# Rebalancing the decay computation, state update, z projection and work pacing of the hybrid SSD block

A Trainium2 kernel in Tile, reviewed for correctness before it was run.

## The reference

~~~python
import jax, jax.numpy as jnp
from jax import lax
import numpy as np
D_MODEL = 1024
BATCH = 1
SEQ = 1024
DEPTH = 1
CHUNK = 64
EPS = 1e-6
SSD_EXPAND = 2
SSD_INNER = SSD_EXPAND * D_MODEL
SSD_HEAD_DIM = 64
SSD_HEADS = SSD_INNER // SSD_HEAD_DIM
SSD_GROUPS = 4
SSD_HPG = SSD_HEADS // SSD_GROUPS
SSD_STATE = 128
SSD_CONV = 4
SSD_XBC = SSD_INNER + 2 * SSD_GROUPS * SSD_STATE
SCONV_DIM = D_MODEL
SCONV_K = 3
FFN_HIDDEN = ((8 * D_MODEL + 767) // 768) * 256
IN_SIZES = (SSD_INNER, SSD_XBC, SSD_HEADS, SCONV_DIM, SCONV_DIM, SCONV_DIM, D_MODEL, D_MODEL)
IN_DIM = sum(IN_SIZES)
IN_SPLITS = tuple(int(v) for v in np.cumsum(IN_SIZES)[:-1])
kernel_name = 'hybrid_ssd_shortconv_gated_block'
def rmsnorm(x, w):
    x32 = x.astype(jnp.float32)
    y = x32 * lax.rsqrt(jnp.mean(x32 * x32, axis=-1, keepdims=True) + EPS)
    return (y * w.astype(jnp.float32)).astype(x.dtype)
def causal_depthwise_conv(x, w):
    k = w.shape[0]
    return lax.conv_general_dilated(
        x, w[:, None, :].astype(x.dtype), window_strides=(1,), padding=[(k - 1, 0)],
        dimension_numbers=('NWC', 'WIO', 'NWC'), feature_group_count=x.shape[-1])
def ssd_chunked_scan(x, dt, a, bm, cm):
    bsz, seqlen = x.shape[0], x.shape[1]
    nc = seqlen // CHUNK
    def to_chunks(t):
        return jnp.moveaxis(t.reshape((bsz, nc, CHUNK) + t.shape[2:]), 1, 0)
    causal = jnp.tril(jnp.ones((CHUNK, CHUNK), dtype=bool))[None, :, :, None, None]
    def step(state, inp):
        xc, dtc, bc, cc = inp
        acum = jnp.cumsum(dtc * a, axis=1)
        seg = acum[:, :, None] - acum[:, None, :]
        decay = jnp.exp(jnp.where(causal, seg, -jnp.inf))
        cb = jnp.einsum('blgn,bsgn->blsg', cc, bc)
        xdt = xc * dtc[..., None]
        scores = cb[..., None] * decay
        y_diag = jnp.einsum('blsgr,bsgrp->blgrp', scores, xdt)
        y_off = jnp.einsum('blgn,bgrpn->blgrp', cc, state) * jnp.exp(acum)[..., None]
        to_end = jnp.exp(acum[:, -1:] - acum)
        new_state = (state * jnp.exp(acum[:, -1])[..., None, None]
                     + jnp.einsum('bsgn,bsgr,bsgrp->bgrpn', bc, to_end, xdt))
        return new_state, y_diag + y_off
    state0 = jnp.zeros((bsz, SSD_GROUPS, SSD_HPG, SSD_HEAD_DIM, SSD_STATE), jnp.float32)
    _, ys = lax.scan(step, state0, (to_chunks(x), to_chunks(dt), to_chunks(bm), to_chunks(cm)))
    return jnp.moveaxis(ys, 0, 1).reshape(x.shape)
def hybrid_mixer(h, w_in, ssd_conv_w, ssd_conv_b, dt_bias, a_log, d_skip, ssd_norm_w,
                 w_ssd_proj, sconv_w, w_sconv_proj, w_o):
    bsz, seqlen, _ = h.shape
    u = h @ w_in
    z, xbc, dt_raw, s_b, s_c, s_x, g_a, g_b = jnp.split(u, IN_SPLITS, axis=-1)
    xbc = jax.nn.silu(causal_depthwise_conv(xbc, ssd_conv_w) + ssd_conv_b)
    xs, bm, cm = jnp.split(xbc, (SSD_INNER, SSD_INNER + SSD_GROUPS * SSD_STATE), axis=-1)
    xs32 = xs.astype(jnp.float32).reshape(bsz, seqlen, SSD_GROUPS, SSD_HPG, SSD_HEAD_DIM)
    dt = jax.nn.softplus(dt_raw.astype(jnp.float32) + dt_bias.astype(jnp.float32))
    dt = dt.reshape(bsz, seqlen, SSD_GROUPS, SSD_HPG)
    a = -jnp.exp(a_log.astype(jnp.float32)).reshape(SSD_GROUPS, SSD_HPG)
    bm32 = bm.astype(jnp.float32).reshape(bsz, seqlen, SSD_GROUPS, SSD_STATE)
    cm32 = cm.astype(jnp.float32).reshape(bsz, seqlen, SSD_GROUPS, SSD_STATE)
    y = ssd_chunked_scan(xs32, dt, a, bm32, cm32)
    y = y + d_skip.astype(jnp.float32).reshape(SSD_GROUPS, SSD_HPG)[..., None] * xs32
    y = y.reshape(bsz, seqlen, SSD_INNER) * jax.nn.silu(z.astype(jnp.float32))
    yg = y.reshape(bsz, seqlen, SSD_GROUPS, SSD_INNER // SSD_GROUPS)
    yg = yg * lax.rsqrt(jnp.mean(yg * yg, axis=-1, keepdims=True) + EPS)
    y = (yg.reshape(bsz, seqlen, SSD_INNER) * ssd_norm_w.astype(jnp.float32)).astype(h.dtype)
    branch_a = y @ w_ssd_proj
    v = causal_depthwise_conv(s_c * s_x, sconv_w)
    branch_b = (s_b * v) @ w_sconv_proj
    merged = jax.nn.sigmoid(g_a) * branch_a + jax.nn.sigmoid(g_b) * branch_b
    return merged @ w_o
def swiglu(h, w_gate, w_up, w_down):
    return (jax.nn.silu(h @ w_gate) * (h @ w_up)) @ w_down
def setup_inputs(seed: int = 0) -> dict:
    key = jax.random.key(seed)
    ks = jax.random.split(key, 20)
    f32 = jnp.float32
    def nrm(k, shape, scale):
        return jax.random.normal(k, shape, f32) * scale
    x = jax.random.normal(ks[0], (BATCH, SEQ, D_MODEL), f32)
    dt_init = jnp.exp(jax.random.uniform(ks[5], (DEPTH, SSD_HEADS), f32, np.log(1e-3), np.log(1e-1)))
    dt_bias = dt_init + jnp.log(-jnp.expm1(-dt_init))
    return {
        'x': x,
        'norm_mix_w': 1.0 + nrm(ks[1], (DEPTH, D_MODEL), 0.05),
        'w_in': nrm(ks[2], (DEPTH, D_MODEL, IN_DIM), D_MODEL ** -0.5),
        'ssd_conv_w': nrm(ks[3], (DEPTH, SSD_CONV, SSD_XBC), SSD_CONV ** -0.5),
        'ssd_conv_b': nrm(ks[4], (DEPTH, SSD_XBC), 0.01),
        'dt_bias': dt_bias,
        'a_log': jnp.log(jax.random.uniform(ks[6], (DEPTH, SSD_HEADS), f32, 1.0, 16.0)),
        'd_skip': 1.0 + nrm(ks[7], (DEPTH, SSD_HEADS), 0.1),
        'ssd_norm_w': 1.0 + nrm(ks[8], (DEPTH, SSD_INNER), 0.05),
        'w_ssd_proj': nrm(ks[9], (DEPTH, SSD_INNER, D_MODEL), SSD_INNER ** -0.5),
        'sconv_w': nrm(ks[10], (DEPTH, SCONV_K, SCONV_DIM), SCONV_K ** -0.5),
        'w_sconv_proj': nrm(ks[11], (DEPTH, SCONV_DIM, D_MODEL), SCONV_DIM ** -0.5),
        'w_o': nrm(ks[12], (DEPTH, D_MODEL, D_MODEL), D_MODEL ** -0.5),
        'norm_ffn_w': 1.0 + nrm(ks[13], (DEPTH, D_MODEL), 0.05),
        'w_gate': nrm(ks[14], (DEPTH, D_MODEL, FFN_HIDDEN), D_MODEL ** -0.5),
        'w_up': nrm(ks[15], (DEPTH, D_MODEL, FFN_HIDDEN), D_MODEL ** -0.5),
        'w_down': nrm(ks[16], (DEPTH, FFN_HIDDEN, D_MODEL), FFN_HIDDEN ** -0.5),
        'final_norm_w': 1.0 + nrm(ks[17], (D_MODEL,), 0.05),
    }
def reference(x, norm_mix_w, w_in, ssd_conv_w, ssd_conv_b, dt_bias, a_log, d_skip, ssd_norm_w,
              w_ssd_proj, sconv_w, w_sconv_proj, w_o, norm_ffn_w, w_gate, w_up, w_down,
              final_norm_w):
    h = x
    for i in range(DEPTH):
        h = h + hybrid_mixer(rmsnorm(h, norm_mix_w[i]), w_in[i], ssd_conv_w[i], ssd_conv_b[i],
                             dt_bias[i], a_log[i], d_skip[i], ssd_norm_w[i], w_ssd_proj[i],
                             sconv_w[i], w_sconv_proj[i], w_o[i])
        h = h + swiglu(rmsnorm(h, norm_ffn_w[i]), w_gate[i], w_up[i], w_down[i])
    return rmsnorm(h, final_norm_w)
_drawn_inputs = setup_inputs
def setup_inputs(seed=0):
    import zlib
    import numpy as np
    out = dict(_drawn_inputs(seed))
    spreads = {}
    factors = {'ssd_conv_b': 8.0}
    for name, (base, spread) in spreads.items():
        noise = np.random.default_rng([zlib.crc32(name.encode()), seed]).standard_normal(out[name].shape)
        drawn = base * np.exp(spread * noise) if base else spread * noise
        out[name] = __import__('jax').numpy.asarray(drawn.astype(out[name].dtype))
    for name, factor in factors.items():
        out[name] = (out[name] * factor).astype(out[name].dtype)
    return out
~~~

## The kernel before

This version passed the check below.

Parts that the change does not touch are left out, as marked.

~~~python
from contextlib import ExitStack
import concourse.bass as bass
import concourse.tile as tile
from concourse import mybir
from concourse._compat import with_exitstack
from concourse.masks import make_identity, make_upper_triangular
F32 = mybir.dt.float32
F32R = mybir.dt.float32r
AF = mybir.ActivationFunctionType
ALU = mybir.AluOpType
P = 128
S = 1024
D = 1024
KT = D // P
NT = S // P
G = 4
HPG = 8
H = G * HPG
NS = 128
INNER = 2048
XBC0 = INNER
B0 = XBC0 + INNER
# ... lines 23 to 29 left out
FH = 2816
FT = FH // P
EPS = 1e-6
NPAGES = 47
@with_exitstack
def hybrid_block(ctx: ExitStack, tc: tile.TileContext, x, nmw, w_in, cw, cb, dtb, alog, dsk, snw,
                 wssd, scw, wsc, wo, nfw, wg, wu, wd, fnw, out):
    nc = tc.nc
    ET = mybir.EngineType
# ... lines 39 to 41 left out
    cp = ctx.enter_context(tc.tile_pool(name="cp", bufs=1))
    pp = ctx.enter_context(tc.tile_pool(name="pp", bufs=NPAGES))
    sp = ctx.enter_context(tc.tile_pool(name="sp", bufs=2))
    sm = ctx.enter_context(tc.tile_pool(name="sm", bufs=8, space=bass.MemoryType.PSUM))
    dr = ctx.enter_context(tc.tile_pool(name="dr", bufs=1, space=bass.MemoryType.DRAM))
# ... lines 47 to 50 left out
    def page(s, shape=(P, 1024), dt=F32):
        return pp.tile(list(shape), dt, tag="pg", name=nm(s))
    def bank(s):
        return sm.tile([P, 512], F32, tag="sm", name=nm(s))
    HB = (P, 2, 512)
    def split(src, s, shape, neg=False):
        hi = page(s + "h", shape, F32R)
        lo = page(s + "l", shape, F32R)
# ... lines 59 to 69 left out
    ident = cp.tile([P, P], F32, name="ident")
    make_identity(nc, ident)
    caus = cp.tile([P, P], F32, name="caus")
    make_upper_triangular(nc, caus, val=1.0, diag=True)
    ones = cp.tile([P, 1], F32, name="ones")
    nc.vector.memset(ones, 1.0)
    epst = cp.tile([P, 1], F32, name="epst")
    nc.vector.memset(epst, EPS)
    def rstd_of(ssq, n, s):
        shp = list(ssq.shape)
        v = sp.tile(shp, F32, tag="rv", name=nm(s + "v"))
        nc.vector.tensor_scalar(v, ssq, 1.0 / n, EPS, op0=ALU.mult, op1=ALU.add)
        r = sp.tile(shp, F32, tag="rr", name=nm(s + "r"))
        nc.scalar.activation(r, v, AF.Sqrt)
        nc.vector.reciprocal(r, r)
        q = sp.tile(shp, F32, tag="rq", name=nm(s + "q"))
# ... lines 86 to 99 left out
    def rows_acc(src, s):
        return src, [], sp.tile([P, len(src)], F32, tag="ssq", name=nm(s + "ss"))
    def rows_sq(src, s, engs="aaaa"):
        acc = rows_acc(src, s)
        for e in engs:
            rows_sq_on(e, acc, s)
        return acc
    def rows_scale(src, xn, ssq, act=(), parts=1):
        r = rstd_of(ssq, D, "n")
        for c in range(parts):
# ... lines 110 to 130 left out
    class Slab:
        def __init__(self, src, shape, s="w"):
            self.src, self.shape, self.s = src, shape, s
            self.st = self.hl = None
        def load(self):
            if self.st is None:
                self.st = page(self.s + "s", self.shape)
                nc.sync.dma_start(self.st, self.src)
        def split(self):
            if self.hl is None:
                self.load()
                self.hl = split(self.st, self.s, self.shape)
                self.st = None
            return self.hl
    def wslab(w, c0, cols=P, r0=0):
        return Slab(w[r0:r0 + D, c0:c0 + cols].rearrange("(k p) f -> p k f", p=P), (P, KT, cols))
    def wrows(w, r0, n, c0, cols):
        return Slab(w[r0:r0 + n * P, c0:c0 + cols].rearrange("(k p) f -> p k f", p=P), (P, n, cols))
    side = []
    def pump(n=1):
        for _ in range(n):
            while side:
# ... lines 153 to 155 left out
                except StopIteration:
                    side.pop(0)
    def drain():
        while side:
            pump()
    aux = []
    def pump_aux():
        while aux:
# ... lines 164 to 166 left out
            except StopIteration:
                aux.pop(0)
    LD, LS = 3, 1
    def run(jobs):
        slabs = [j[0] for j in jobs]
        for i, (slab, pe, ev) in enumerate(jobs):
            slab.split()
            for k in range(i + 1, min(i + 1 + LS, len(slabs))):
                slabs[k].split()
            for k in range(i + 1, min(i + 1 + LD, len(slabs))):
                slabs[k].load()
            wh, wl = slab.hl
            slab.hl = None
            ev(pe(wh, wl))
            del wh, wl
    def every(gen):
        for _ in gen:
            pass
    xt = [page("x") for _ in range(NT)]
    wdt_s = sp.tile([P, KT * H], F32, tag="eb", bufs=3, name="wdts").rearrange("p (k h) -> p k h", h=H)
    warm = cp.tile([P, 1], F32, name="warm")
    nc.scalar.activation(warm, epst, AF.Sqrt)
    for i in range(4):
        nc.sync.dma_start(xt[i], x[i * P:(i + 1) * P, :])
    consts = page("c")
    ra, rb = consts[0:96, 0:P], consts[0:80, P:2 * P]
    nc.gpsimd.dma_start(ra, cw[0].rearrange("k (i p) -> (k i) p", p=P))
    nc.gpsimd.dma_start(rb[0:8, :], nmw.rearrange("o (i p) -> (o i) p", p=P))
    nc.gpsimd.dma_start(rb[8:16, :], nfw.rearrange("o (i p) -> (o i) p", p=P))
    nc.gpsimd.dma_start(rb[16:40, :], cb.rearrange("o (i p) -> (o i) p", p=P))
    nc.gpsimd.dma_start(rb[40:56, :], snw.rearrange("o (i p) -> (o i) p", p=P))
    nc.gpsimd.dma_start(rb[56:80, :], scw[0].rearrange("k (i p) -> (k i) p", p=P))
    def more_loads():
        for i in range(4, NT):
            nc.sync.dma_start(xt[i], x[i * P:(i + 1) * P, :])
    d2 = cp.tile([16, 2], F32, name="d2")
    dtbc = cp.tile([H, 1], F32, name="dtbc")
    al = cp.tile([P, 1], F32, name="al")
# ... lines 205 to 209 left out
    rd = sp.tile([P, 512], F32, tag="st", name="rd")[:16, 0:P].rearrange("a (b c) -> a b c", c=64)
    cols = cp.tile([P, 192], F32, name="cols")
# ... lines 212 to 218 left out
    ac_d = dr.tile([NT, H, P], F32, name="ac_d")
    e_d = dr.tile([NT, H, P], F32, name="e_d")
    xbc_g = [dr.tile([6 * P, S], F32, name=f"xbc_g{i}") for i in range(G)]
    z_g = [dr.tile([512, S], F32, name=f"z_g{i}") for i in range(G)]
    z_d = [z_g[i // 4][i % 4 * P:i % 4 * P + P, :] for i in range(16)]
    b12_d = dr.tile([2, P, 2, 512], F32, name="b12_d")
    y_g = [dr.tile([512, S], F32, name=f"y_g{i}") for i in range(G)]
    v_g = [dr.tile([512, S], F32, name=f"v_g{i}") for i in range(2)]
    xbc_d = [xbc_g[i // 4][(2 + i % 4) * P:(3 + i % 4) * P, :] for i in range(16)] + \
        [xbc_g[i % 4][i // 4 % 2 * P:i // 4 % 2 * P + P, :] for i in range(16, 24)]
    v_d = [v_g[i // 4][i % 4 * P:i % 4 * P + P, :] for i in range(KT)]
    ga_a, gb_a = dr.tile([D, S], F32, name="ga_a"), dr.tile([D, S], F32, name="gb_a")
    ga_d = [ga_a[i * P:i * P + P, :] for i in range(KT)]
    gb_d = [gb_a[i * P:i * P + P, :] for i in range(KT)]
    rs_d = [dr.tile([4, P], F32, name=f"rs_d{i}") for i in range(2 * G)]
    dtt = cp.tile([P, NT, H], F32, name="dtt")
    wdt = cp.tile([P, NT, H], F32, name="wdt")
    pac = cp.tile([P, NT, H], F32, name="pac")
    V = nc.vector
    def time_steps(ps):
        a = cp.tile([P, 1], F32, name="a")
        nc.scalar.activation(a, al, AF.Exp)
        V.tensor_scalar_mul(a, a, -1.0)
        t1, t2 = page("ts", (P, 4, 256)), page("ts", (P, 4, 256))
        u, e, r, q, ac = t1[:, 0], t1[:, 1], t1[:, 2], t1[:, 3], t2[:, 0]
        raw = page("tr", (H, S))
        for hf in range(2):
            nc.scalar.activation(raw[:, hf * 512:hf * 512 + 512], ps[hf][:H], AF.Identity, bias=dtbc)
        for i in range(4):
            nc.sync.dma_start(u[32 * i:32 * i + 32, :], raw[:, i * 256:i * 256 + 256])
        nc.gpsimd.memset(ac, 1.0)
        nc.gpsimd.memset(ac.rearrange("h (c l) -> h c l", l=P)[:, :, 0:1], 0.0)
        def rest():
            yield
            yield
            yield
            V.scalar_tensor_tensor(e, u, -1.0, u, op0=ALU.mult, op1=ALU.max)
            nc.scalar.activation(e, e, AF.Exp, scale=-1.0)
            yield
            V.tensor_scalar_add(r, e, 2.0)
# ... lines 259 to 264 left out
            for n in (15, 13, 11, 9, 7, 5, 3):
                V.scalar_tensor_tensor(r, r, 2.0 / n, q, op0=ALU.add, op1=ALU.mult)
                if n in (11, 5):
                    yield
            V.scalar_tensor_tensor(r, r, 2.0, e, op0=ALU.add, op1=ALU.mult)
            V.scalar_tensor_tensor(u, u, 0.0, r, op0=ALU.max, op1=ALU.add)
            yield
            V.tensor_scalar_mul(e, u, a)
            V.tensor_tensor_scan(q, ac, e, 0.0, op0=ALU.mult, op1=ALU.add)
            yield
            def keep(d, t):
                for i in range(4):
                    nc.sync.dma_start(d[2 * i:2 * i + 2].rearrange("c h l -> h c l"),
                                      t[32 * i:32 * i + 32, :].rearrange("h (c l) -> h c l", l=P))
            keep(ac_d, q)
            q3 = q.rearrange("h (c l) -> h c l", l=P)
            r3 = r.rearrange("h (c l) -> h c l", l=P)
            V.tensor_sub(r3, q3[:, :, P - 1:P].to_broadcast([P, 2, P]), q3)
            yield
            nc.scalar.activation(r, r, AF.Exp)
            nc.scalar.activation(e, q, AF.Exp)
            keep(e_d, e)
            yield
            V.tensor_mul(r, r, u)
            yield
            for src, dst in ((u, dtt), (q, pac), (r, wdt)):
                pt = bank("tt")
                for c in range(2):
                    nc.tensor.transpose(pt[:, c * P:(c + 1) * P], src[:, c * P:(c + 1) * P], ident)
                for c in range(2):
                    nc.scalar.activation(dst.rearrange("p (q c) h -> p c q h", c=2)[:, c],
                                         pt[:, c * P:(c + 1) * P].rearrange("p (q h) -> p q h", h=H), AF.Copy)
            yield
        side.append(rest())
    halves, norms, kept = {}, [], {}
    def want(i, part):
        if i < 2 * G:
            g, o = i // 2, i % 2 * 512
            if part < 2:
                t = page("bc", (P, 4, 256))
                src = xbc_g[g][0:512, o + part * 256:o + part * 256 + 256]
            else:
                t = page("x1", HB)
                src = xbc_g[g][512:768, o:o + 512]
            nc.sync.dma_start(t, src.rearrange("(j p) l -> p j l", p=P))
            halves[i, part] = t
    items = [(g, c) for g in range(G) for c in range(NT)]
    bufs, cur = {}, {}
    def prep(j):
        g, c = items[j]
        ab = bufs[j] = page("ab", (P, HPG, P))
        nc.sync.dma_start(ab.rearrange("p h l -> p (h l)"),
                          ac_d[c, g * HPG:g * HPG + HPG].rearrange("h l -> (h l)").partition_broadcast(P))
    def prep_eb(j):
        g, c = items[j]
        if c > 0:
            eb = bufs["e", j] = sp.tile([P, 4, P], F32, tag="eb", bufs=3, name=nm("eb"))
            for i in range(2):
                nc.sync.dma_start(eb[64 * i:64 * i + 64, :, :],
                                  e_d[c, g * HPG:g * HPG + HPG].rearrange("(r j) l -> j r l", j=2)[i].partition_broadcast(64))
    def prep2(j):
        g, c = items[j]
        ab = bufs[j]
        if 0 < c < NT - 1:
            bufs["c", j] = cd = sp.tile([P, HPG], F32, tag=f"cd{j % 2}", name=nm("cd"))
            nc.scalar.activation(cd, ab[:, :, P - 1], AF.Exp)
        for h in range(HPG):
            nc.scalar.activation(ab[:, h, :], ab[:, h, :], AF.Relu, scale=-1.0,
                                 bias=pac[:, c, g * HPG + h:g * HPG + h + 1])
        nc.scalar.activation(ab, ab, AF.Exp, scale=-1.0)
    def sources(j):
        c = items[j][1]
        t, x1 = cur[j // 4]["bc"][c % 4 // 2], cur[j // 4]["x1"]
        cs, ch = slice(c % 2 * P, c % 2 * P + P), slice(c % 4 * P, c % 4 * P + P)
        return t[:, 0, cs], t[:, 1, cs], [t[:, 2, cs], t[:, 3, cs], x1[:, 0, ch], x1[:, 1, ch]]
    def part1(j):
        g, c = items[j]
        hs = slice(g * HPG, (g + 1) * HPG)
        if c % 4 == 0:
            cur[j // 4] = {"bc": {0: halves.pop((j // 4, 0))}, "x1": halves.pop((j // 4, 2)),
                           "y": [page("y", HB) for _ in range(2)]}
            want(j // 4, 1)
        if c % 4 == 2:
            cur[j // 4]["bc"][1] = halves.pop((j // 4, 1))
            want(j // 4 + 1, 0)
        if c % 4 == 3:
            want(j // 4 + 1, 2)
        bt, ct, xs = sources(j)
        last = c == NT - 1
        if j + 2 < len(items):
            prep(j + 2)
# ... lines 356 to 362 left out
        px3 = pxt.rearrange("p (h d) -> p h d", d=64)
        xx = page("xx", (P, 2, HPG, 64))
        ops = None
        if not last:
            bh = sp.tile([P, P], F32R, tag="bh", name=nm("bh"))
            nc.scalar.activation(bh, pcb[:, P:2 * P], AF.Copy)
            V.tensor_mul(xx[:, 1], px3, wdt[:, c, hs].unsqueeze(2).to_broadcast([P, HPG, 64]))
            xw = page("xw", (P, 2, HPG * 64), F32R)
            xwf = xx[:, 1].rearrange("p h d -> p (h d)")
            nc.scalar.activation(xw[:, 0], xwf, AF.Copy)
        V.tensor_mul(xx[:, 0], px3, dtt[:, c, hs].unsqueeze(2).to_broadcast([P, HPG, 64]))
        cbm = sp.tile([P, P], F32, tag="cbm", name=nm("cbm"))
        V.tensor_mul(cbm, pcb[:, 0:P], caus)
        if not last:
            bl = sp.tile([P, P], F32R, tag="bl", name=nm("bl"))
            V.tensor_sub(bl, pcb[:, P:2 * P], bh.bitcast(F32))
        ab = bufs.pop(j)
        V.tensor_mul(ab, ab, cbm.unsqueeze(1).to_broadcast([P, HPG, P]))
        if not last:
            V.tensor_sub(xw[:, 1], xwf, xw[:, 0].bitcast(F32))
            ops = bh, bl, xw
        y = cur[j // 4]["y"]
        for r in range(4):
            nc.scalar.activation(y[r // 2][:, r % 2, c % 4 * P:c % 4 * P + P], xs[r], AF.Copy, scale=dkc(4 * g + r))
        if j + 1 < len(items):
            prep2(j + 1)
        bufs["p", j] = xx, ops, ab
    def part2(j):
        g, c = items[j]
        last = c == NT - 1
        ct = sources(j)[1]
        xx, ops, ab = bufs.pop(("p", j))
        t = xx[:, 1].rearrange("p h d -> p (h d)")
        y = [p[:, :, c % 4 * P:c % 4 * P + P] for p in cur[j // 4]["y"]]
        state = cur.get("state")
        if not last:
            ns = sp.tile([P, HPG * 64], F32, tag="st", name=nm("st"))
            if c > 0:
                V.tensor_mul(ns.rearrange("p (h d) -> p h d", d=64), state.rearrange("p (h d) -> p h d", d=64),
                             bufs.pop(("c", j)).unsqueeze(2).to_broadcast([P, HPG, 64]))
        if c > 0:
            poff = bank("poff")
            for r in range(4):
                nc.tensor.matmul(poff[:, r * P:(r + 1) * P], state[:, r * P:(r + 1) * P], ct, start=True, stop=True)
            V.tensor_mul(t, poff, bufs.pop(("e", j)).rearrange("p r l -> p (r l)"))
        if not last:
            bh, bl, xw = ops
            pst = bank("pst")
            mm3(pst, bh, bl, xw[:, 0], xw[:, 1], True, True)
            if c == 0:
                nc.scalar.activation(ns, pst, AF.Copy)
            else:
                V.tensor_add(ns, ns, pst)
            cur["state"] = ns
        pdg = bank("pdg")
        for r in range(4):
            for i in range(2):
                nc.tensor.matmul(pdg[64 * i:64 * i + 64, r * P:(r + 1) * P], xx[:, 0, 2 * r + i, :],
                                 ab[:, 2 * r + i, :], start=True, stop=True)
        if c > 0:
            V.tensor_add(t, t, pdg)
        for i in range(2):
            o = slice(i * 2 * P, i * 2 * P + 2 * P)
            src = (t if c > 0 else pdg)[:, o].rearrange("p (r l) -> p r l", l=P)
            V.tensor_add(y[i], y[i], src)
        if c % 4 == 3:
            norms.append(norm(g, c // 4, *cur.pop(j // 4)["y"]))
        if j + 2 < len(items):
            prep_eb(j + 2)
    def norm(g, hf, y0, y1):
        ys, o = (y0, y1), slice(hf * 512, hf * 512 + 512)
        for i in range(2):
            z = page("z", HB)
            nc.sync.dma_start(z, z_g[g][256 * i:256 * i + 256, o].rearrange("(r p) l -> p r l", p=P))
            if i == 0:
                zs = z
# ... lines 439 to 461 left out
        rst = sp.tile([4, P], F32, tag="rst", name=nm("rst"))
# ... lines 463 to 513 left out
    def conv_silu(i):
# ... lines 515 to 527 left out
        return f
    def silu_z(i):
        def f(u):
            nc.scalar.activation(u, u, AF.Silu)
# ... lines 532 to 554 left out
    def conv_sb(j):
# ... lines 556 to 562 left out
        return f
    def gate_raw(dst):
        hold = []
        def f(ps, hf):
            if hf == 0:
                hold.append(page("gt"))
# ... lines 569 to 572 left out
    NEG_A, NEG_B = (1, 3, 4, 5, 7), (1, 2, 4, 6, 7)
    A_OF = {1: "A11", 2: "A12", 3: "S4", 4: "A22", 5: "S1", 6: "S2", 7: "S3"}
    B_OF = {1: "B11", 2: "B21", 3: "B22", 4: "T4", 5: "T1", 6: "T2", 7: "T3"}
    ORDER = (1, 2, 6, 5, 7, 3, 4)
# ... lines 577 to 602 left out
    def weight_forms(s, kind, kh):
        return {f"{kind}{i}": dr.tile([kh * P, 576], F32, name=f"{s}_d{i}")[:, 0:512] for i in range(1, 5)}
    FU = FT // 2
# ... lines 606 to 690 left out
    T = {}
# ... lines 692 to 699 left out
    class Pair:
# ... lines 701 to 704 left out
        def sums(self, what):
            y, x = self.y.st, self.x.st
            if what == "S3":
                V.tensor_sub(y, y, x)
            elif what == "S2":
                self.s2 = page("s2", (P, 4, P))
                V.tensor_sub(self.s2, x[:, 4:8], y[:, 0:4])
            elif what == "S1":
                V.tensor_add(x[:, 0:4], x[:, 0:4], x[:, 4:8])
            elif what == "S4":
                V.tensor_add(y[:, 4:8], y[:, 0:4], y[:, 4:8])
        def source(self, what):
            return {"A1": lambda: self.y.st, "S4": lambda: self.y.st, "S2": lambda: self.s2,
                    "S1": lambda: self.x.st[:, 0:4], "A2": lambda: self.x.st[:, 4:8]}[what]()
        def hi(self, what):
            if what in ("A1", "S4"):
                t = [page("wh", (P, KT, P), F32R), page("wl", (P, KT, P), F32R)]
            else:
                p = page("wk", (P, 2, 4, P), F32R)
                t = [p[:, 0], p[:, 1]]
            self.hl[what] = t
            nc.scalar.activation(t[0], self.source(what), AF.Copy)
        def lo(self, what):
            h, l = self.hl.pop(what)
            V.tensor_sub(l, self.source(what), h.bitcast(F32))
            if what in ("A1", "S4"):
# ... lines 731 to 734 left out
        def pe(self, n):
            ah, al = self.ops.pop(n)
            if n == 1:
                self.b = bank("pb")
# ... lines 739 to 741 left out
            for k in range(4):
                bh, bl = half_b(B_OF[n], k)
                mmc(o, ah[:, k], al[:, k], bh, bl, k == 0 and n in (1, 2, 5), k == 3 and n in (2, 3, 4))
        def ev(self, n):
            lo, hi = slice(0, 512), slice(512, 1024)
            if n == 1:
                self.u1 = page("u")
                nc.scalar.activation(self.u1[:, lo], self.b, AF.Copy)
            elif n == 2:
                V.tensor_add(self.u1[:, lo], self.u1[:, lo], self.d)
            elif n == 6:
                nc.scalar.activation(self.u1[:, hi], self.b, AF.Copy)
            elif n == 5:
                self.u2 = page("u")
                nc.scalar.activation(self.u2[:, hi], self.d, AF.Copy)
            elif n == 7:
                V.tensor_add(self.u2[:, hi], self.u2[:, hi], self.b)
            elif n == 3:
                V.tensor_add(self.u1[:, hi], self.u1[:, hi], self.d)
                side.append(self.done[0](self.u1))
                self.u1 = self.d = None
            else:
                nc.scalar.activation(self.u2[:, lo], self.b, AF.Copy)
                side.append(self.done[1](self.u2))
                self.u2 = self.b = None
    z_pairs = [Pair(i * P, (silu_z(i), silu_z(i + 1))) for i in range(0, 12, 2)]
    x_pairs = [Pair(XBC0 + i * P, (conv_silu(i), conv_silu(i + 1))) for g in range(G)
               for i in (4 * g, 4 * g + 2)]
    bc_pairs = [Pair(XBC0 + i * P, (conv_silu(i), conv_silu(i + 1))) for i in (16, 18, 20, 22)]
    sc_pairs = [Pair(c0 + j * P, (f(j), f(j + 1))) for j in (0, 2, 4, 6)
                for c0, f in ((SC0, conv_sc), (SX0, conv_sx), (SB0, conv_sb))]
    first = z_pairs[:3]
    rest_p = []
    conv_p = [bc_pairs[0], bc_pairs[2], x_pairs[0], x_pairs[1], x_pairs[2], x_pairs[3], bc_pairs[1], bc_pairs[3]] + \
        x_pairs[4:]
    free_p = sc_pairs + z_pairs[3:]
    while conv_p or free_p:
        if conv_p:
            rest_p.append(conv_p.pop(0))
        if free_p:
            rest_p.append(free_p.pop(0))
    pairs = first + rest_p
    NF = len(first)
    slots = [(p, n) for n in (1, 2, 5, 6, 7, 3, 4) for p in first] + \
        [(p, n) for p in rest_p for n in ORDER]
    STAGES = {1: ((2, "A1", 3), (0, "A1", 2)), 2: (), 6: ((1, "S3", 3), (1, "S2", 3), (2, "S2", 3), (0, "S2", 2)),
# ... lines 788 to 790 left out
    for i, (p, n) in enumerate(slots):
        for stage, what, d in STAGES[n]:
            if p not in first or what not in ("S3", "A1"):
                when.setdefault(i - d, []).append((stage, i, p, what))
        if p in first and n == 5:
            when.setdefault(i - 4, []).append((1, i, p, "S3"))
    def make(i):
        for stage, _, p, what in sorted(when.pop(i, []), key=lambda e: e[:2]):
            (p.lo, p.sums, p.hi)[stage](what)
    loaded = [0]
    def load_pairs(n):
        while loaded[0] < min(n, len(pairs)):
            pairs[loaded[0]].y.load()
            pairs[loaded[0]].x.load()
            loaded[0] += 1
    def slot(i):
        p, n = slots[i]
        p.pe(n)
        p.ev(n)
    z_held = []
    def z_raw(i):
        def f(ps, hf):
            if hf == 0:
                z_held.append((i, page("gt")))
            nc.scalar.activation(z_held[-1][1][:, hf * 512:hf * 512 + 512], ps, AF.Copy)
            if hf and len(z_held) == 2:
                for k, t in z_held:
                    nc.scalar.activation(t, t, AF.Silu)
                    nc.scalar.dma_start(z_d[k], t)
                z_held.clear()
        return f
    direct = [(wslab(w_in, i * P), z_raw(i)) for i in range(12, 16)]
    for j in range(KT):
        direct += [(wslab(w_in, GA0 + j * P), gate_raw(ga_d[j])), (wslab(w_in, GB0 + j * P), gate_raw(gb_d[j]))]
    scan_steps = scans()
    turn, SCAN_STEPS = [0, 0], 2 * G * NT + 1
    def pump_scan(n=1):
        for _ in range(n):
            next(scan_steps, None)
    def direct_hi(slab):
        slab.load()
        slab.hl = page("wh", slab.shape, F32R), page("wl", slab.shape, F32R)
        nc.scalar.activation(slab.hl[0], slab.st, AF.Copy)
    def direct_lo(slab):
        V.tensor_sub(slab.hl[1], slab.st, slab.hl[0].bitcast(F32))
        slab.st = None
    def direct_tile(i):
        slab, ev = direct[i]
        wh, wl = slab.hl
        slab.hl = None
        for hf in range(2):
            ps = bank("pr")
            for k in range(KT):
                bh, bl = half_b(f"B{k // 4 + 1}{hf + 1}", k % 4)
                mm3(ps, wh[:, k, :], wl[:, k, :], bh, bl, k == 0, k == KT - 1)
                turn[0] += 1
                due = turn[0] * SCAN_STEPS // (len(direct) * 2 * KT - 4)
                if due > turn[1]:
                    turn[1] = due
                    pump_scan()
                if k % 8 == 5:
                    pump_aux()
                if i + 1 < len(direct) and (hf, k) == (0, 1):
                    direct_hi(direct[i + 1][0])
                if i + 1 < len(direct) and (hf, k) == (0, 7):
                    direct_lo(direct[i + 1][0])
                if i + 2 < len(direct) and (hf, k) == (0, 2):
                    direct[i + 2][0].load()
            ev(ps, hf)
    TO = {1: (0, 0), 2: (0, 0), 6: (0, 1), 5: (1, 1), 7: (1, 1), 3: (0, 1), 4: (1, 0)}
    class Merge:
# ... lines 862 to 864 left out
        def first(self, c):
# ... lines 866 to 869 left out
            if c.k == 0:
                self.g[i, j] = [page("gt", HB) for _ in range(2)]
                for m in range(2):
                    cols_of(self.gd[512 * i + 256 * m:512 * i + 256 * m + 256, :], j, 2)(self.g[i, j][m])
# ... lines 874 to 876 left out
        def ev(self, n, m, o):
            i, j = TO[n]
            if n in (1, 6, 5) and m == 0:
                self.c[i, j] = [page("mc", HB) for _ in range(2)]
            if n == 4:
                t = self.g[i, j][m // 2]
                V.scalar_tensor_tensor(t[:, m % 2, :], t[:, m % 2, :], -1.0, o, op0=ALU.mult, op1=ALU.mult)
                self.c[i, j] = self.g[i, j]
            else:
                t = self.c[i, j][m // 2][:, m % 2, :]
                if n in (1, 6, 5):
                    nc.scalar.activation(t, o, AF.Copy, scale=1.0 if i == j else -1.0)
                else:
                    (V.tensor_add if i == j else V.tensor_sub)(t, t, o)
            if m == 3 and n in (2, 7, 3, 4):
                side.append(self.gated(n, i, j))
        def gated(self, n, i, j):
            if n == 4:
                yield
            for p in range(2):
                t = self.c[i, j][p]
                if n != 4:
                    V.tensor_mul(t, t, self.g[i, j][p])
                if self.plus is not None:
                    V.tensor_add(t, t, self.plus[i, j][p])
                yield
            del self.g[i, j]
            if self.plus is not None:
                yield from self.sums(n)
        def sums(self, n):
# ... lines 907 to 925 left out
    my = Merge(ga_a, mv.c)
    def a_raw(w, at):
        return lambda f, k, n: blk(w, at(int(f[2]) - 1, k), n, int(f[1]) - 1)
    def fa_v(f, k, n):
# ... lines 930 to 942 left out
    A_IN_C = {"A11": (0, 0), "A12": (1, 0), "A22": (1, 1)}
# ... lines 944 to 949 left out
    sq1 = cp.tile([P, NT, 2], F32, name="sq1")
# ... lines 951 to 964 left out
    def h1_rows(half, act):
        ts = range(4 * half, 4 * half + 4)
        s = sp.tile([P, 4], F32, tag="ssq", name=nm("hss"))
# ... lines 968 to 977 left out
    h1_d = [dr.tile([P, D], F32, name=f"h1_d{i}") for i in range(NT)]
    u_d = [dr.tile([P, FU, 512], F32, name=f"u_d{i}") for i in range(7)]
    U_AT = {"A11": 0, "A12": 1, "A22": 2, "S1": 3, "S2": 4, "S3": 5, "S4": 6}
    def ffn_phase():
        T = {}
        nfn = cp.tile([P, KT], F32, name="nfn")
# ... lines 984 to 1023 left out
        def unit(u):
            raw, opd, cur = {}, {}, {}
            MADE = {"A11": ("A11", None), "A12": ("A12", None), "A22": ("A22", None), "S1": ("A21", "A22"),
# ... lines 1027 to 1058 left out
            def ev(n):
# ... lines 1060 to 1070 left out
                elif n == 6:
                    cur["c12"] = page("c", HB)
                    for m in range(2):
                        nc.scalar.activation(cur["c12"][:, m, :], b[m], AF.Copy, scale=-1.0)
                elif n == 5:
                    c = cur["c22"] = page("c", HB)
                    for m in range(2):
                        nc.scalar.activation(c[:, m, :], d[m], AF.Copy)
                elif n == 7:
                    c = cur.pop("c22")
                    for m in range(2):
                        V.tensor_add(c[:, m, :], c[:, m, :], b[m])
                    gated(c, cur["ub"][:, 0, :])
                elif n == 3:
                    c = cur.pop("c12")
                    for m in range(2):
                        V.tensor_sub(c[:, m, :], c[:, m, :], d[m])
                    gated(c, cur["ua"][:, 1, :])
                else:
                    g = page("sg", (P, 512))
                    nc.scalar.activation(g, b[0], AF.Silu)
                    V.tensor_mul(cur["ub"][:, 1, :], b[1], g)
                    ua, ub = cur["ua"], cur["ub"]
                    cur.clear()
                    def sums():
                        us, ut = page("us", HB), page("ut", HB)
# ... lines 1097 to 1104 left out
                        for name, t in (("A11", a11), ("A12", a12), ("A22", a22), ("S1", s1), ("S2", s2), ("S3", s3),
                                        ("S4", s4)):
                            nc.sync.dma_start(u_d[U_AT[name]][:, u, :], t)
                        yield
                    later.append(sums())
            return [(lambda n=n: prep(n), lambda n=n: pe(n), lambda n=n: ev(n)) for n in ORDER], load
        units = [unit(u) for u in range(FU)]
        steps = [s for st, _ in units for s in st]
        loads = [(u, f) for u in range(FU) for f in ("A11", "A12", "S1", "S2", "S3", "S4", "A22")]
        done = [0]
        def load_to(n):
            while done[0] < min(n, len(loads)):
                u, f = loads[done[0]]
                units[u][1](f)
                done[0] += 1
        def early_weights():
            load_to(3)
            yield
            load_to(4)
            steps[0][0]()
            yield
            steps[1][0]()
            load_to(5)
            yield
            load_to(6)
            yield
            steps[2][0]()
            load_to(8)
            yield
            steps[7][0]()
            load_to(9)
            yield
        weights, rows = early_weights(), first_half()
        while ms.at < len(ms.chunks):
            c = ms.step()
            pump(2)
            if c.n in (6, 3) or c.n == 2:
                next(weights, None)
            for _ in range({(7, 0): 2, (7, 2): 4, (4, 0): 6, (4, 2): 2}.get((c.n, c.k), 0)):
                next(rows, None)
        every(weights)
        every(rows)
        rows1 = h1_rows(1, (3,))
        gen = second_half(rows1)
        steps[0][1]()
        steps[0][2]()
        steps[8][0]()
        steps[3][0]()
        steps[1][1]()
        for _ in range(4):
            next(gen, None)
        steps[1][2]()
        for _ in range(4):
            next(gen, None)
        steps[7][1]()
        steps[7][2]()
        next(gen, None)
        steps[8][1]()
        next(gen, None)
        steps[8][2]()
        for s in range(2, 6):
            steps[s][1]()
            steps[s][2]()
            next(gen, None)
            if s < 5:
                steps[s + 2][0]()
                load_to(s + 8)
        every(gen)
        sq = cp.tile([P, NT, 2], F32, name="sqf")
        fo = [None] * NT
        fb = []
        def fa_d(f, k, n):
            return lambda t: nc.sync.dma_start(t, u_d[U_AT[f]][:, k:k + n, :])
        def fb_d(f, k, n):
            return wfrm(w_d, f, k, n) if f[0] == "T" else blk(wd, FU * (int(f[1]) - 1) + k, n, int(f[2]) - 1)
        def ev_d(n, m, o):
            i, j = TO[n]
# ... lines 1182 to 1185 left out
        def squares(n, m):
            i, j = TO[n]
            t = 4 * i + m
            if fo[t] is None:
                fo[t] = page("fo")
            no = slice(j * 512, j * 512 + 512)
            nc.scalar.activation(fo[t][:, no], h1[t][:, no], AF.Square, accum_out=sq[:, t, j:j + 1])
        def rstd2_of(ssq, n, s):
            shp = list(ssq.shape)
            r = sp.tile(shp, F32, tag="rr", name=nm(s + "r"))
            nc.scalar.activation(r, ssq, AF.Sqrt, scale=1.0 / n, bias=epst)
            v = sp.tile(shp, F32, tag="rv", name=nm(s + "v"))
            V.tensor_scalar(v, ssq, 1.0 / n, EPS, op0=ALU.mult, op1=ALU.add)
            V.reciprocal(r, r)
            q = sp.tile(shp, F32, tag="rq", name=nm(s + "q"))
            V.tensor_mul(q, r, r)
            V.tensor_mul(q, q, v)
            V.scalar_tensor_tensor(r, q, -3.0, r, op0=ALU.add, op1=ALU.mult)
            return r
        def finish(ms):
            s = sp.tile([P, len(ms), 1], F32, tag="fss", name=nm("fss"))
            V.tensor_add(s, sq[:, ms[0]:ms[-1] + 1, 0:1], sq[:, ms[0]:ms[-1] + 1, 1:2])
            return rstd2_of(s.rearrange("p a b -> p (a b)"), D, "f")
        def out_rows(t, r, n):
            no = slice(n * 512, n * 512 + 512)
            V.scalar_tensor_tensor(fo[t][:, no], h1[t][:, no], r, fb[0][:, no], op0=ALU.mult, op1=ALU.mult)
        def half_done():
            r = finish(range(4))
# ... lines 1214 to 1280 left out
    def wdt_split():
        for d in range(2):
            t = sp.tile([P, 512], F32R, tag="st", name=nm("wdt"))
            wdt_hl.append(t[:, 0:KT * H].rearrange("p (k h) -> p k h", h=H))
        nc.scalar.activation(wdt_hl[0], wdt_s, AF.Copy)
        V.tensor_sub(wdt_hl[1], wdt_s, wdt_hl[0].bitcast(F32))
    def steps_pe(hf, part):
        wh, wl = wdt_hl
        if part == 0:
# ... lines 1290 to 1462 left out
_INS = ['x', 'norm_mix_w', 'w_in', 'ssd_conv_w', 'ssd_conv_b', 'dt_bias', 'a_log', 'd_skip', 'ssd_norm_w',
        'w_ssd_proj', 'sconv_w', 'w_sconv_proj', 'w_o', 'norm_ffn_w', 'w_gate', 'w_up', 'w_down', 'final_norm_w']
_OUTS = [((1, 1024, 1024), 'float32')]
def kernel(**inputs):
# ... lines 1467 to 1473 left out
    for name in _INS:
        a = _np.ascontiguousarray(inputs[name])
        arrays[f"in_{name}_dram"] = a
        args.append(nc.dram_tensor(f"in_{name}_dram", a.shape, _mybir.dt.from_np(a.dtype), kind="ExternalInput").ap())
    for i, (shape, dtype) in enumerate(_OUTS):
        dt = _mybir.dt.from_np(_np.dtype(dtype))
        args.append(nc.dram_tensor(f"out_{i}_dram", shape, dt, kind="ExternalOutput").ap())
# ... lines 1481 to 1485 left out
~~~

## The change

The change shifts work between ScalarE, VectorE and TensorE around the chunked scan. Decay factors become one biased `Exp` per head, with the clamp at 1 fused into the VectorE multiply by the masked `cbm`, and odd chunks decay the state on ScalarE. The last four z tiles join the paired (Strassen-style) projection, so the direct phase holds only the gate tiles and the scan is paced slightly ahead of them. Input loads are spread over two DMA queues, and one FFN operand is prepared earlier.

~~~diff
--- before.py
+++ after.py
@@ -186,9 +186,9 @@
     wdt_s = sp.tile([P, KT * H], F32, tag="eb", bufs=3, name="wdts").rearrange("p (k h) -> p k h", h=H)
     warm = cp.tile([P, 1], F32, name="warm")
     nc.scalar.activation(warm, epst, AF.Sqrt)
     for i in range(4):
-        nc.sync.dma_start(xt[i], x[i * P:(i + 1) * P, :])
+        (nc.scalar if i % 2 else nc.sync).dma_start(xt[i], x[i * P:(i + 1) * P, :])
     consts = page("c")
     ra, rb = consts[0:96, 0:P], consts[0:80, P:2 * P]
     nc.gpsimd.dma_start(ra, cw[0].rearrange("k (i p) -> (k i) p", p=P))
     nc.gpsimd.dma_start(rb[0:8, :], nmw.rearrange("o (i p) -> (o i) p", p=P))
@@ -232,9 +232,9 @@
     gb_d = [gb_a[i * P:i * P + P, :] for i in range(KT)]
     rs_d = [dr.tile([4, P], F32, name=f"rs_d{i}") for i in range(2 * G)]
     dtt = cp.tile([P, NT, H], F32, name="dtt")
     wdt = cp.tile([P, NT, H], F32, name="wdt")
-    pac = cp.tile([P, NT, H], F32, name="pac")
+    nac = cp.tile([P, NT, H], F32, name="nac")
     V = nc.vector
     def time_steps(ps):
         a = cp.tile([P, 1], F32, name="a")
         nc.scalar.activation(a, al, AF.Exp)
@@ -286,15 +286,16 @@
             keep(e_d, e)
             yield
             V.tensor_mul(r, r, u)
             yield
-            for src, dst in ((u, dtt), (q, pac), (r, wdt)):
+            for src, dst in ((u, dtt), (q, nac), (r, wdt)):
                 pt = bank("tt")
                 for c in range(2):
                     nc.tensor.transpose(pt[:, c * P:(c + 1) * P], src[:, c * P:(c + 1) * P], ident)
                 for c in range(2):
                     nc.scalar.activation(dst.rearrange("p (q c) h -> p c q h", c=2)[:, c],
-                                         pt[:, c * P:(c + 1) * P].rearrange("p (q h) -> p q h", h=H), AF.Copy)
+                                         pt[:, c * P:(c + 1) * P].rearrange("p (q h) -> p q h", h=H), AF.Copy,
+                                         scale=-1.0 if dst is nac else 1.0)
             yield
         side.append(rest())
     halves, norms, kept = {}, [], {}
     def want(i, part):
@@ -328,11 +329,9 @@
         if 0 < c < NT - 1:
             bufs["c", j] = cd = sp.tile([P, HPG], F32, tag=f"cd{j % 2}", name=nm("cd"))
             nc.scalar.activation(cd, ab[:, :, P - 1], AF.Exp)
         for h in range(HPG):
-            nc.scalar.activation(ab[:, h, :], ab[:, h, :], AF.Relu, scale=-1.0,
-                                 bias=pac[:, c, g * HPG + h:g * HPG + h + 1])
-        nc.scalar.activation(ab, ab, AF.Exp, scale=-1.0)
+            nc.scalar.activation(ab[:, h, :], ab[:, h, :], AF.Exp, bias=nac[:, c, g * HPG + h:g * HPG + h + 1])
     def sources(j):
         c = items[j][1]
         t, x1 = cur[j // 4]["bc"][c % 4 // 2], cur[j // 4]["x1"]
         cs, ch = slice(c % 2 * P, c % 2 * P + P), slice(c % 4 * P, c % 4 * P + P)
@@ -376,9 +375,9 @@
         if not last:
             bl = sp.tile([P, P], F32R, tag="bl", name=nm("bl"))
             V.tensor_sub(bl, pcb[:, P:2 * P], bh.bitcast(F32))
         ab = bufs.pop(j)
-        V.tensor_mul(ab, ab, cbm.unsqueeze(1).to_broadcast([P, HPG, P]))
+        V.scalar_tensor_tensor(ab, ab, 1.0, cbm.unsqueeze(1).to_broadcast([P, HPG, P]), op0=ALU.min, op1=ALU.mult)
         if not last:
             V.tensor_sub(xw[:, 1], xwf, xw[:, 0].bitcast(F32))
             ops = bh, bl, xw
         y = cur[j // 4]["y"]
@@ -396,9 +395,14 @@
         y = [p[:, :, c % 4 * P:c % 4 * P + P] for p in cur[j // 4]["y"]]
         state = cur.get("state")
         if not last:
             ns = sp.tile([P, HPG * 64], F32, tag="st", name=nm("st"))
-            if c > 0:
+            if c % 2:
+                cd = bufs.pop(("c", j))
+                for h in range(HPG):
+                    nc.scalar.activation(ns[:, 64 * h:64 * h + 64], state[:, 64 * h:64 * h + 64], AF.Copy,
+                                         scale=cd[:, h:h + 1])
+            elif c > 0:
                 V.tensor_mul(ns.rearrange("p (h d) -> p h d", d=64), state.rearrange("p (h d) -> p h d", d=64),
                              bufs.pop(("c", j)).unsqueeze(2).to_broadcast([P, HPG, 64]))
         if c > 0:
             poff = bank("poff")
@@ -763,9 +767,9 @@
             else:
                 nc.scalar.activation(self.u2[:, lo], self.b, AF.Copy)
                 side.append(self.done[1](self.u2))
                 self.u2 = self.b = None
-    z_pairs = [Pair(i * P, (silu_z(i), silu_z(i + 1))) for i in range(0, 12, 2)]
+    z_pairs = [Pair(i * P, (silu_z(i), silu_z(i + 1))) for i in range(0, 16, 2)]
     x_pairs = [Pair(XBC0 + i * P, (conv_silu(i), conv_silu(i + 1))) for g in range(G)
                for i in (4 * g, 4 * g + 2)]
     bc_pairs = [Pair(XBC0 + i * P, (conv_silu(i), conv_silu(i + 1))) for i in (16, 18, 20, 22)]
     sc_pairs = [Pair(c0 + j * P, (f(j), f(j + 1))) for j in (0, 2, 4, 6)
@@ -806,21 +810,9 @@
     def slot(i):
         p, n = slots[i]
         p.pe(n)
         p.ev(n)
-    z_held = []
-    def z_raw(i):
-        def f(ps, hf):
-            if hf == 0:
-                z_held.append((i, page("gt")))
-            nc.scalar.activation(z_held[-1][1][:, hf * 512:hf * 512 + 512], ps, AF.Copy)
-            if hf and len(z_held) == 2:
-                for k, t in z_held:
-                    nc.scalar.activation(t, t, AF.Silu)
-                    nc.scalar.dma_start(z_d[k], t)
-                z_held.clear()
-        return f
-    direct = [(wslab(w_in, i * P), z_raw(i)) for i in range(12, 16)]
+    direct = []
     for j in range(KT):
         direct += [(wslab(w_in, GA0 + j * P), gate_raw(ga_d[j])), (wslab(w_in, GB0 + j * P), gate_raw(gb_d[j]))]
     scan_steps = scans()
     turn, SCAN_STEPS = [0, 0], 2 * G * NT + 1
@@ -843,9 +835,10 @@
             for k in range(KT):
                 bh, bl = half_b(f"B{k // 4 + 1}{hf + 1}", k % 4)
                 mm3(ps, wh[:, k, :], wl[:, k, :], bh, bl, k == 0, k == KT - 1)
                 turn[0] += 1
-                due = turn[0] * SCAN_STEPS // (len(direct) * 2 * KT - 4)
+                at = min(turn[0] / (len(direct) * 2 * KT - 4), 1.0)
+                due = int(SCAN_STEPS * at * (1.15 - 0.15 * at))
                 if due > turn[1]:
                     turn[1] = due
                     pump_scan()
                 if k % 8 == 5:
@@ -1131,8 +1124,9 @@
             steps[2][0]()
             load_to(8)
             yield
             steps[7][0]()
+            steps[3][0]()
             load_to(9)
             yield
         weights, rows = early_weights(), first_half()
         while ms.at < len(ms.chunks):
@@ -1148,9 +1142,8 @@
         gen = second_half(rows1)
         steps[0][1]()
         steps[0][2]()
         steps[8][0]()
-        steps[3][0]()
         steps[1][1]()
         for _ in range(4):
             next(gen, None)
         steps[1][2]()
~~~

## The check

The check is the build for the chip, then a run in the instruction-level simulator with its race detector on. The run must end, and the outputs must be finite and agree with the reference within bounds. The ways it can end:

A. it passes
B. a data race: two accesses to the same memory (SBUF, PSUM or DRAM) that nothing orders, a PSUM bank conflict among them
C. a semaphore race: a wait that different increments can meet, or an increment or clear that is not ordered with a wait and can change what the wait sees
D. deadlock or hang: instructions wait on each other for ever, whether the build finds the cycle, the simulator stops, or the run times out
E. NaN or inf turns up in an output or on the way
F. wrong values: finite, but they differ from the reference by more than the check allows
G. a read of memory that was never written or still holds another tile's data, or an access out of bounds
H. the build refuses the kernel: no space, an operand or instruction that the hardware rules do not allow, or a check of the builder such as low-precision accumulation
I. the chip stops the program with an error

## The review, before the run

**Decay range, the place that deserves least trust.** Before, `AF.Relu, scale=-1.0, bias=pac` and then `Exp, scale=-1.0` gave exp(-max(ac_s - ac_l, 0)), which is at most 1 everywhere. Now `AF.Exp, bias=nac[...]` writes exp(ac_l - ac_s) over the whole 128×128 square, non-causal half included. `ac` falls along the chunk, so l=0, s=127 gives a positive exponent equal to 127 steps of dt·|a|.

- fp32 exp overflows above about 88.7, so a head overflows when its mean dt·|a| exceeds about 0.70.
- `dt_raw` is close to N(0,1), so for small `dt_init` the mean dt is about 1.65·`dt_init`. At `dt_init` 0.1 it is nearer 0.15.
- |a| is uniform in 1 to 16. With `dt_init` 0.08 and |a| = 12, dt·|a| is about 1.5 and the exponent about 190.
- `dt_init` is log-uniform in 1e-3 to 1e-1, so about 12 % of heads overflow. That is around four of 32, and a seed with none has a chance of about 2 %.

`ab` therefore almost certainly holds +inf after the `Exp`. The next reader, `V.scalar_tensor_tensor(ab, ab, 1.0, cbm..., op0=ALU.min, op1=ALU.mult)`, turns inf into 1 and multiplies by the zero of `cbm`. The final arithmetic is right and no inf·0 forms. Whether the run survives depends on the simulator accepting a non-finite instruction result. The old form never produced one.

**Scan pacing.** `SCAN_STEPS` is 65. The old integer formula reached 65 at turn 316 of 320. Now `at` saturates at 1.0 from turn 252 of 256. In doubles `1.15 - 0.15` is 1 - 2^-53, and 65 times that rounds to 65 - 2^-46, so `int` gives 64. The loop makes 64 pumps, never 65. If omitted code drains `scan_steps` after the direct tiles, this is harmless. If not, the tail of the scan is lost, possibly the last `part2` and its `norm`, and `y_g[3]` would be partly unwritten.

**nac.** `dst is nac` compares the same object, and the copy applies scale -1. `AF.Copy` with a negative scale is already used in `Merge.ev`. All visible uses of `pac` are replaced. On the diagonal the exponent is zero, and the min also caps rounding.

**cd.** It is read from `ab[:, :, P - 1]` before the heads are overwritten in place, and tracked dependencies order that. It is created for 0 < c < 7. `part2` pops it once for c = 1, 3, 5 on ScalarE and once for c = 2, 4, 6 on VectorE. The [P,1] scale on `AF.Copy` has a precedent in the `dkc` call. The eight 64-column slices cover all 512 columns of `ns`.

**STT operand.** The broadcast `cbm` has the same shape as in the old `tensor_mul`, and scalar 1.0 is an immediate. Legal.

**PSUM.** No bank is added. The transposes still use `bank("tt")`, with the same readers.

**z tiles 12 to 15.** `silu_z` covers them through eight pairs. They finish before the direct phase, so group 3's read of `z_g` comes no earlier relative to its write. `rest_p` drains both lists (12 conv and 17 free pairs).

**DMA queues.** `xt[1]` and `xt[3]` move to the ScalarE queue. Each has its own page and tracked completion, so queue order does not matter.

**Pages (47 slots).** `steps[3][0]` runs earlier, so its operand pages live through the end of the merge phase. Its S1 raw is loaded by `load_to(3)`, and S2's prep still precedes it. Removing `z_raw` frees two pages, but in another phase. The full count needs omitted code, so a slot deadlock stays possible.

**Races.** Every new access goes through tracked tiles, and no manual semaphore was touched.

Chances: A 36 %, B 2 %, C 1 %, D 7 %, E 45 %, F 3 %, G 4 %, H 2 %, I 0 %.

Forecast: E.

## The result

The version produced NaN or inf.

~~~text
NonfiniteError: dt.float32@ab_618_4838_set+256:[[1024, 128], [1, 128]]_acted has 726 nonfinite elements, 4.43115234375%
~~~

## The repair

A later version passed the same check. Against the failing version:

~~~diff
--- before.py
+++ after.py
@@ -227,19 +227,19 @@
     xbc_d = [xbc_g[i // 4][(2 + i % 4) * P:(3 + i % 4) * P, :] for i in range(16)] + \
         [xbc_g[i % 4][i // 4 % 2 * P:i // 4 % 2 * P + P, :] for i in range(16, 24)]
     v_d = [v_g[i // 4][i % 4 * P:i % 4 * P + P, :] for i in range(KT)]
     ga_a, gb_a = dr.tile([D, S], F32, name="ga_a"), dr.tile([D, S], F32, name="gb_a")
     ga_d = [ga_a[i * P:i * P + P, :] for i in range(KT)]
     gb_d = [gb_a[i * P:i * P + P, :] for i in range(KT)]
     rs_d = [dr.tile([4, P], F32, name=f"rs_d{i}") for i in range(2 * G)]
     dtt = cp.tile([P, NT, H], F32, name="dtt")
     wdt = cp.tile([P, NT, H], F32, name="wdt")
-    nac = cp.tile([P, NT, H], F32, name="nac")
+    pac = cp.tile([P, NT, H], F32, name="pac")
     V = nc.vector
     def time_steps(ps):
         a = cp.tile([P, 1], F32, name="a")
         nc.scalar.activation(a, al, AF.Exp)
         V.tensor_scalar_mul(a, a, -1.0)
         t1, t2 = page("ts", (P, 4, 256)), page("ts", (P, 4, 256))
         u, e, r, q, ac = t1[:, 0], t1[:, 1], t1[:, 2], t1[:, 3], t2[:, 0]
         raw = page("tr", (H, S))
         for hf in range(2):
@@ -281,26 +281,25 @@
             r3 = r.rearrange("h (c l) -> h c l", l=P)
             V.tensor_sub(r3, q3[:, :, P - 1:P].to_broadcast([P, 2, P]), q3)
             yield
             nc.scalar.activation(r, r, AF.Exp)
             nc.scalar.activation(e, q, AF.Exp)
             keep(e_d, e)
             yield
             V.tensor_mul(r, r, u)
             yield
-            for src, dst in ((u, dtt), (q, nac), (r, wdt)):
+            for src, dst in ((u, dtt), (q, pac), (r, wdt)):
                 pt = bank("tt")
                 for c in range(2):
                     nc.tensor.transpose(pt[:, c * P:(c + 1) * P], src[:, c * P:(c + 1) * P], ident)
                 for c in range(2):
                     nc.scalar.activation(dst.rearrange("p (q c) h -> p c q h", c=2)[:, c],
-                                         pt[:, c * P:(c + 1) * P].rearrange("p (q h) -> p q h", h=H), AF.Copy,
-                                         scale=-1.0 if dst is nac else 1.0)
+                                         pt[:, c * P:(c + 1) * P].rearrange("p (q h) -> p q h", h=H), AF.Copy)
             yield
         side.append(rest())
     halves, norms, kept = {}, [], {}
     def want(i, part):
         if i < 2 * G:
             g, o = i // 2, i % 2 * 512
             if part < 2:
                 t = page("bc", (P, 4, 256))
                 src = xbc_g[g][0:512, o + part * 256:o + part * 256 + 256]
@@ -324,19 +323,21 @@
                 nc.sync.dma_start(eb[64 * i:64 * i + 64, :, :],
                                   e_d[c, g * HPG:g * HPG + HPG].rearrange("(r j) l -> j r l", j=2)[i].partition_broadcast(64))
     def prep2(j):
         g, c = items[j]
         ab = bufs[j]
         if 0 < c < NT - 1:
             bufs["c", j] = cd = sp.tile([P, HPG], F32, tag=f"cd{j % 2}", name=nm("cd"))
             nc.scalar.activation(cd, ab[:, :, P - 1], AF.Exp)
         for h in range(HPG):
-            nc.scalar.activation(ab[:, h, :], ab[:, h, :], AF.Exp, bias=nac[:, c, g * HPG + h:g * HPG + h + 1])
+            nc.scalar.activation(ab[:, h, :], ab[:, h, :], AF.Relu, scale=-1.0,
+                                 bias=pac[:, c, g * HPG + h:g * HPG + h + 1])
+        nc.scalar.activation(ab, ab, AF.Exp, scale=-1.0)
     def sources(j):
         c = items[j][1]
         t, x1 = cur[j // 4]["bc"][c % 4 // 2], cur[j // 4]["x1"]
         cs, ch = slice(c % 2 * P, c % 2 * P + P), slice(c % 4 * P, c % 4 * P + P)
         return t[:, 0, cs], t[:, 1, cs], [t[:, 2, cs], t[:, 3, cs], x1[:, 0, ch], x1[:, 1, ch]]
     def part1(j):
         g, c = items[j]
         hs = slice(g * HPG, (g + 1) * HPG)
         if c % 4 == 0:
@@ -370,19 +371,19 @@
             xwf = xx[:, 1].rearrange("p h d -> p (h d)")
             nc.scalar.activation(xw[:, 0], xwf, AF.Copy)
         V.tensor_mul(xx[:, 0], px3, dtt[:, c, hs].unsqueeze(2).to_broadcast([P, HPG, 64]))
         cbm = sp.tile([P, P], F32, tag="cbm", name=nm("cbm"))
         V.tensor_mul(cbm, pcb[:, 0:P], caus)
         if not last:
             bl = sp.tile([P, P], F32R, tag="bl", name=nm("bl"))
             V.tensor_sub(bl, pcb[:, P:2 * P], bh.bitcast(F32))
         ab = bufs.pop(j)
-        V.scalar_tensor_tensor(ab, ab, 1.0, cbm.unsqueeze(1).to_broadcast([P, HPG, P]), op0=ALU.min, op1=ALU.mult)
+        V.tensor_mul(ab, ab, cbm.unsqueeze(1).to_broadcast([P, HPG, P]))
         if not last:
             V.tensor_sub(xw[:, 1], xwf, xw[:, 0].bitcast(F32))
             ops = bh, bl, xw
         y = cur[j // 4]["y"]
         for r in range(4):
             nc.scalar.activation(y[r // 2][:, r % 2, c % 4 * P:c % 4 * P + P], xs[r], AF.Copy, scale=dkc(4 * g + r))
         if j + 1 < len(items):
             prep2(j + 1)
         bufs["p", j] = xx, ops, ab
@@ -390,24 +391,19 @@
         g, c = items[j]
         last = c == NT - 1
         ct = sources(j)[1]
         xx, ops, ab = bufs.pop(("p", j))
         t = xx[:, 1].rearrange("p h d -> p (h d)")
         y = [p[:, :, c % 4 * P:c % 4 * P + P] for p in cur[j // 4]["y"]]
         state = cur.get("state")
         if not last:
             ns = sp.tile([P, HPG * 64], F32, tag="st", name=nm("st"))
-            if c % 2:
-                cd = bufs.pop(("c", j))
-                for h in range(HPG):
-                    nc.scalar.activation(ns[:, 64 * h:64 * h + 64], state[:, 64 * h:64 * h + 64], AF.Copy,
-                                         scale=cd[:, h:h + 1])
-            elif c > 0:
+            if c > 0:
                 V.tensor_mul(ns.rearrange("p (h d) -> p h d", d=64), state.rearrange("p (h d) -> p h d", d=64),
                              bufs.pop(("c", j)).unsqueeze(2).to_broadcast([P, HPG, 64]))
         if c > 0:
             poff = bank("poff")
             for r in range(4):
                 nc.tensor.matmul(poff[:, r * P:(r + 1) * P], state[:, r * P:(r + 1) * P], ct, start=True, stop=True)
             V.tensor_mul(t, poff, bufs.pop(("e", j)).rearrange("p r l -> p (r l)"))
         if not last:
             bh, bl, xw = ops
~~~

## Which parts matter

Each of these was run through the same check:

- only the part of the repair at lines 296 to 297 (from `pt[:, c * P:(c + 1) * P].rearrange("p (q h) -> p q h", h=H), AF.Copy,`) of the failing version: gave wrong values ("output 0 (1, 1024, 1024): relative error 2.043e-01 (under 2e-2 is asked for); farthest at (0, 112, 577): 1.8259438276290894 for 0.49069228768348694")
- only the part of the repair at lines 379 to 379 (from `V.scalar_tensor_tensor(ab, ab, 1.0, cbm.unsqueeze(1).to_broadcast([P, `) of the failing version: produced NaN or inf, as before
- only the part of the repair at lines 399 to 404 (from `if c % 2:`) of the failing version: produced NaN or inf, as before
- the repair without its part at lines 379 to 379 (from `V.scalar_tensor_tensor(ab, ab, 1.0, cbm.unsqueeze(1).to_broadcast([P, `) of the failing version: passed the check
- the repair without its part at lines 399 to 404 (from `if c % 2:`) of the failing version: passed the check

## Why

**The fault.** In the failing version `prep2` computes each head's decay square with one instruction: `nc.scalar.activation(ab[:, h, :], ab[:, h, :], AF.Exp, bias=nac[...])`. Before it runs, `ab` holds the cumulative sum ac_l, broadcast to every partition. `nac` holds -ac_s for partition s, because the copies after the transposes use `scale=-1.0 if dst is nac else 1.0`. The result is exp(ac_l - ac_s) for every pair (s, l), including the pairs that causality discards.

The cumulative sum never rises within a 128-step chunk. `V.tensor_scalar_mul(e, u, a)` multiplies a softplus value by a negative `a`, and the scan restarts where `ac` is set to 0. Where l < s the exponent is therefore zero or positive. It equals the sum of dt·|a| over s - l steps. fp32 exp overflows above about 88.7.

The message agrees. In `+256:[[1024, 128], [1, 128]]` the partition step is 1024 = 8 heads × 128, so offset 256 is head slot h = 2. The region is that head's 128 × 128 square as the `Exp` wrote it. 726 of 16384 elements is 4.43 %. With equal steps, the pairs at distance k or more number n(n+1)/2 with n = 128 - k. That gives 703 for n = 37 and 741 for n = 38. So k is about 90, and dt·|a| about 0.98 per step. This is an estimate; real steps vary.

The clamp comes too late. `op0=ALU.min` against 1.0 runs on VectorE after ScalarE has written the infinity to `ab`. The check stops at the ScalarE result.

**What the repair does.** It restores `AF.Relu, scale=-1.0, bias=pac`, which forms max(ac_s - ac_l, 0). It then applies `AF.Exp, scale=-1.0`, so the exponent is never positive and every result is at most 1. It also restores the unsigned copy into `pac`, since the Relu form needs +ac_s as bias. This removes the overflow at its source and does not merely hide it from the check. On causal pairs both forms give the same value.

**What the partial runs decide.**

- Restoring only the unsigned copy left `Exp` with bias +ac_s, so the exponent was ac_l + ac_s. That is never positive, so nothing overflowed, but the decay was wrong: relative error 2.043e-01. The negated bias was needed for the values, and it also made the exponent positive where l < s.
- Restoring only `V.tensor_mul(ab, ab, cbm...)` still gave NaN or inf. The full repair with the fused `min` and `mult` kept passed. That line is neither cause nor cure; once `ab` is at most 1, the min changes nothing.
- Restoring only the VectorE state decay still gave NaN or inf. The full repair with the ScalarE decay on odd chunks kept passed. That line has nothing to do with the fault.

The repair leaves the x loads on two queues, the eight z pairs, the new scan pacing and the earlier `steps[3][0]()` untouched. The passing run clears them all.

**Not settled.** The `Relu` and `Exp` lines were not restored alone (not run). By the arithmetic, with the negated copy kept they would give exp(ac_l + ac_s), which is finite and wrong. Nor was a run made with the non-finite check off, so whether the late min would have given correct outputs is not run.

## On a chip

Perhaps only the checker objects: if VectorE's min of infinity and 1 is 1, the zeros of `cbm` then discard it and the output is right, but no run shows this. The Trainium skill, page "ScalarE: Activation LUTs", gives exp of +Inf as +Inf and says that out-of-range inputs are clamped; nothing shown states what a large finite exponent yields or how VectorE's min treats an infinity, so harm on a chip is neither shown nor excluded.

## The review in hindsight

The review forecast E and named the cause in its first section. The deciding step was to evaluate the new `Exp` over the whole square, "non-causal half included", and to put numbers on the exponent from the input distributions: a mean dt·|a| above about 0.70 overflows. The run's rough figure of 0.98 for the reported head lies above that bound. The review also saw that the min follows the write, and that "The old form never produced one."

Its remaining doubt on this point was whether the run would accept a non-finite instruction result. The message names the result of an activation, so it did not.

The pacing worry was computed correctly: 64 pumps, not 65. It proved harmless, because the repaired version keeps that formula and passes; the omitted code could not be consulted. The review's clearances of the `scalar_tensor_tensor` operand and of the `cd` handling were confirmed by the two runs that kept those lines and passed.

## What to carry to other kernels

When a clamp is moved from before an exponential to after it, bound the exponent over every element the instruction writes, including those a later mask discards. A min or a multiplication by zero downstream does not stop a check that looks at the activation's result. For decay matrices, work out the largest sum of steps across the chunk from the input distributions and compare it with about 88.7 in fp32. A bias whose sign changes must change together with the instruction that reads it: here one half of that pair restored alone gave finite but wrong values.
